# A change to a kernel

A Trainium2 kernel in raw Bass. Each change is traced through the code before it is run; then its result is given, and at the end why.

## The inputs

From the reference program:

~~~python
D_MODEL = 1024
BATCH = 1
SEQ = 512
DEPTH = 2
N_EVEN = (DEPTH + 1) // 2
N_ODD = DEPTH // 2
D_FF = 2816
MIX_WIDTH = D_MODEL
HALF = MIX_WIDTH // 2
CONV_WIDTH = 4
RG_WIDTH = HALF
RG_BLOCKS = 8
RG_BLK = RG_WIDTH // RG_BLOCKS
RG_C = 8.0
ML_HEADS = 4
ML_DH = HALF // ML_HEADS
ML_CHUNK = 64
ML_NORM_EPS = 1e-6
RK_WIDTH = HALF
RK_HEADS = 8
RK_DH = RK_WIDTH // RK_HEADS
RK_DECAY_LORA = 32
RK_A_LORA = 32
RK_G_LORA = 64
RK_NORM_EPS = 64e-5
GLA_HEADS = 4
GLA_DK = 64
GLA_DV = HALF // GLA_HEADS
GLA_GATE_LORA = 16
GLA_TAU = 16.0
GLA_CHUNK = 64
GLA_NORM_EPS = 1e-5
DEEPNORM_ALPHA = (2.0 * DEPTH) ** 0.25
DEEPNORM_BETA = (8.0 * DEPTH) ** -0.25
LN_EPS = 1e-5
EVEN_SIZES = (RG_WIDTH, RG_WIDTH, 2 * HALF, HALF, HALF, 2 * ML_HEADS)
EVEN_IN = sum(EVEN_SIZES)
RK_SIZES = (RK_WIDTH, RK_WIDTH, RK_WIDTH, RK_DECAY_LORA, RK_A_LORA, RK_G_LORA)
RK_IN = sum(RK_SIZES)
GLA_SIZES = (GLA_HEADS * GLA_DK, GLA_HEADS * GLA_DK, HALF, GLA_GATE_LORA, HALF)
GRID_W = 64
NA_KH = 8
def setup_inputs(seed=0):
    out = dict(first_inputs(seed))
    for name, value in second_inputs(seed + 1).items():
        if name != "x":
            out[name + "_2"] = value
    return out
def setup_inputs(seed=0):
    import zlib
    import numpy as np
    out = dict(_drawn_inputs(seed))
    spreads = {}
    factors = {'mem_norm_g_2': 2.716}
    for name, (base, spread) in spreads.items():
        noise = np.random.default_rng([zlib.crc32(name.encode()), seed]).standard_normal(out[name].shape)
        drawn = base * np.exp(spread * noise) if base else spread * noise
        out[name] = __import__('jax').numpy.asarray(drawn.astype(out[name].dtype))
    for name, factor in factors.items():
        out[name] = (out[name] * factor).astype(out[name].dtype)
    return out
~~~

## The kernel

This version passes the check below. Parts that the changes do not touch are left out, as marked.

~~~python
from contextlib import ExitStack, nullcontext
import numpy as np
import concourse.bass as bass
from concourse import mybir
from dataclasses import dataclass
F32 = mybir.dt.float32
F32R = mybir.dt.float32r
ALU = mybir.AluOpType
ACT = mybir.ActivationFunctionType
AX_X = mybir.AxisListType.X
P = 128
S = 512
# ... lines 13 to 22 left out
PRIME = 4
# ... lines 24 to 35 left out
    def __init__(self, sem, base=PRIME):
        self.sem, self.base = sem, base
    def at(self, n):
        return self.base + n
# ... lines 40 to 62 left out
    at = 0
# ... lines 64 to 102 left out
MEMORY_AHEAD = 2
# ... lines 104 to 120 left out
    at, out = 0, {}
# ... lines 122 to 130 left out
        at = start[name]
# ... lines 132 to 171 left out
    def wait(self, n=None):
# ... lines 173 to 193 left out
def program(nc, t):
# ... lines 195 to 198 left out
    with ctx:
        def sb(name, shape, dt=F32, scope=ctx):
            return scope.enter_context(nc.sbuf_tensor(name, shape, dt))
        signals = {}
        def signal(name):
            if name not in signals:
                signals[name] = Signal(ctx.enter_context(nc.semaphore(name)))
            return signals[name]
# ... lines 207 to 212 left out
        x_hi = sb("x_hi", [P, KT, S], F32R)
        x_lo = sb("x_lo", [P, KT, S], F32R)
# ... lines 215 to 221 left out
        bank = [two_banks[:, 0:S], two_banks[:, S:]]
        bank += [ctx.enter_context(nc.psum_tensor(f"bank{b}", [P, S], F32)) for b in range(2, 8)]
        const = {name: consts[:, n, :] if n < 2 else mixer_consts[:, n - 2, :] for n, name in enumerate(const_names)}
# ... lines 225 to 232 left out
        hi_ready, lo_ready, chunk_used = signal("hi_ready"), signal("lo_ready"), signal("chunk_used")
        psum_ready = signal("psum_ready")
        part_ready, part_free = signal("part_ready"), signal("part_free")
        half_psum, half_shifted, half_centred, half_squared, half_part, half_means, half_var, half_rstd = (
            [signal(f"{n}{p}") for p in range(2)]
            for n in ("half_psum", "half_shifted", "half_centred", "half_squared", "half_part", "half_means", "half_var",
                      "half_rstd"))
        zsum_ready, mean_ready, centred = signal("zsum_ready"), signal("mean_ready"), signal("centred")
        lead_scaled, lead_shifted, var_ready = signal("lead_scaled"), signal("lead_shifted"), signal("var_ready")
        square_ready, square_used, scale_ready = signal("square_ready"), signal("square_used"), signal("scale_ready")
        scaled, x_ready, split_ready = signal("scaled"), signal("x_ready"), signal("split_ready")
        act_ready, product_ready, rounded = signal("act_ready"), signal("product_ready"), signal("rounded")
        rest_ready, z_ready = signal("rest_ready"), signal("z_ready")
        bank_free = [signal("bank_free0"), signal("bank_free1")]
        dve_chain, act_chain = signal("dve_chain"), signal("act_chain")
        gates_ready, decay_ready, inflow_ready, state_ready = (
            signal(n) for n in ("gates_ready", "decay_ready", "inflow_ready", "state_ready"))
        qk_ready, vt_ready, vt_psum, rows_ready, frame_ready, u_ready = (
            signal(n) for n in ("qk_ready", "vt_ready", "vt_psum", "rows_ready", "frame_ready", "u_ready"))
        score_ready, weight_arg, weight_ready, floor_ready, masked = (
            signal(n) for n in ("score_ready", "weight_arg", "weight_ready", "floor_ready", "masked"))
        attended, h_ready, y_ready, pair_ready = (signal(n) for n in ("attended", "h_ready", "y_ready", "pair_ready"))
        corner_ready, corner_psum, corner_copied = (signal(n) for n in ("corner_ready", "corner_psum", "corner_copied"))
        mem_squared, mem_scaled, kv_used = signal("mem_squared"), signal("mem_scaled"), signal("kv_used")
        kv_values, kv_keys = signal("kv_values"), signal("kv_keys")
        mem_loaded = ctx.enter_context(nc.semaphore("mem_loaded"))
        kv_loaded = [ctx.enter_context(nc.semaphore(f"kv_loaded{n}")) for n in range(3)]
# ... lines 260 to 265 stand in the diff
        x_kept = nc.dram_tensor("x_kept", (P, KT, S), F32, kind="Internal").ap()
        x_stored = Signal(ctx.enter_context(nc.semaphore("x_stored")), 0)
        x_back = Signal(ctx.enter_context(nc.semaphore("x_back")), 0)
        gate_psum, branch_ready, o_rounded, o_ready = (signal(n) for n in ("gate_psum", "branch_ready", "o_rounded", "o_ready"))
        top_ready = signal("top_ready")
        block_hi, block_lo, block_used, block_sums = (signal(n) for n in ("block_hi", "block_lo", "block_used", "block_sums"))
        combined, first_copied = signal("combined"), signal("first_copied")
        t_raw, t_rounded, t_low = (signal(n) for n in ("t_raw", "t_rounded", "t_low"))
        bias_loaded = [Signal(ctx.enter_context(nc.semaphore(f"bias_loaded{n}")), 0) for n in range(2)]
        groups_loaded = [Signal(ctx.enter_context(nc.semaphore(f"groups_loaded{n}")), 0) for n in range(2)]
        stage_no = [0]
        def end_stage(**counts):
            for name, n in counts.items():
                signals[name].advance(n)
            stage_no[0] += 1
        def half(n0, i, u):
            return i + (n0 + u) // 2
        def fetch(sp, n0, i, u, size):
            c, s = i * 2 + (n0 + u), (n0 + u) % 2
            sp.wait_ge(lo_ready.sem, c + (PRIME - 1))
            sp.dma_start(raw[:, s, 0:size], t["weights"][c, :, 0:size]).then_inc(raw_loaded[s], 16)
# ... lines 287 to 291 left out
        def split_lo(dve, n0, i, u, size):
            c, s = i * 2 + (n0 + u), (n0 + u) % 2
            dve.wait_ge(hi_ready.sem, c + (PRIME + 1))
            dve.tensor_tensor(w_lo[:, s, 0:size], raw[:, s, 0:size], w_hi[:, s, 0:size].bitcast(F32),
                              ALU.subtract).then_inc(lo_ready.sem, 1)
# ... lines 297 to 317 left out
        def linear(pe, out, s, at, kts, hi, lo, first=True, last=True, group=True):
# ... lines 319 to 326 left out
        def warm(pe, b, n):
            for _ in range(n):
                pe.matmul(bank[b][:, :], const["identity"], X[:, 0, :], start=True, stop=True)
        def x_parts():
            return (lambda k: x_hi[:, k, :]), (lambda k: x_lo[:, k, :])
        first_raw = [ctx.enter_context(nc.semaphore(f"first_raw{q}")) for q in range(4)]
        c_next = [0]
        blocks = ExitStack()
        open_block = [None]
        def stage_block(joined=False):
            if not joined:
                blocks.close()
                open_block[0] = blocks.enter_context(nc.Block())
            return nullcontext(open_block[0])
        def quarter(w, q):
            return w.rearrange("p (v c) -> p v c", v=2)[:, :, 256 * q:256 * q + 256]
        with stage_block() as block:
            @block.sync
            def _(sp):
# ... lines 346 to 348 left out
                for q in range(4):
                    sp.dma_start(quarter(raw[:, 0, :], q), quarter(t["weights"][0], q)).then_inc(first_raw[q], 16)
# ... lines 351 to 379 left out
        def early_lo(dve, nb, c, v):
            dve.wait_ge(hi_ready.sem, PRIME + c + 1)
            dve.tensor_tensor(nb.early[v][1], raw[:, c % 2, :], nb.early[v][0].bitcast(F32),
                              ALU.subtract).then_inc(lo_ready.sem, 1)
# ... lines 384 to 389 left out
        def lead_vector(dve, n0, third=CHUNK):
            nb = norm[0]
            def centre(t, k):
                x = X[:, k, halves[t]]
                dve.tensor_tensor(x, x, bank[7 - t][:, 0:HS], ALU.subtract).then_inc(lead_shifted.sem, 1)
# ... lines 395 to 415 left out
        def lead_scalar(act, n0, third=CHUNK):
# ... lines 417 to 421 left out
            for t in range(2):
                for k in range(KT):
# ... lines 424 to 426 left out
                    act.activation(x_hi[:, k, halves[t]], x, ACT.Identity, bias=bias).then_inc(x_ready.sem, 1)
# ... lines 428 to 517 left out
        def centre_vector(dve, n, scale, b, before=BEFORE, shift=SHIFT):
# ... lines 519 to 629 left out
        def swiglu(l, which):
# ... lines 631 to 634 left out
            with scope:
# ... lines 636 to 684 left out
                with stage_block(True) as block:
# ... lines 686 to 932 left out
                    def _(dve):
# ... lines 934 to 973 left out
                        def sums(j, u, ms):
                            a, s1, s2, s3, s4 = raw_block(u, 2), *(sum_block(m) for m in range(4))
                            for m in ms:
                                if m == 0:
                                    if isinstance(j, int):
                                        dve.wait_ge(raw_loaded[(n0 + u) % 2], ((n0 + j) // 2 + 1) * 16)
                                    else:
                                        dve.wait_ge(raw_loaded[(n0 + u) % 2], (j - u) * 8 + ((n0 + u) // 2 + 1) * 16)
                                    if j is S0:
                                        dve.wait_ge(chunk_used.sem, PRIME + n0 + 2)
                                    else:
                                        dve.wait_ge(block_lo.sem, block_lo.at(-6 * S0 + 4) + (j - 1) * 6)
                                    ins = dve.tensor_tensor(s1, raw_block(u, 0), raw_block(u, 1), ALU.add)
                                elif m == 1:
                                    dve.wait_ge(block_sums.sem, block_sums.at(-4 * S0 + 1) + j * 4)
                                    ins = dve.tensor_tensor(s2, s1, a, ALU.subtract)
                                elif m == 2:
                                    ins = dve.tensor_tensor(s3, a, raw_block(u, 0), ALU.subtract)
                                else:
                                    dve.wait_ge(block_sums.sem, block_sums.at(-4 * S0 + 2) + j * 4)
                                    if j is not S0:
                                        dve.wait_ge(lo_ready.sem, j + (PRIME + n0))
                                    ins = dve.tensor_tensor(s4, raw_block(u, 3), s2, ALU.subtract)
                                ins.then_inc(block_sums.sem, 1)
# ... lines 998 to 1117 left out
        def part_of_output(pe, c0, i, kts, first):
            j, v = divmod(i, 2)
            c = c0 + j
            return linear(pe, bank[i][:, :], c % 2, (v * KT + kts[0]) * P, kts, *x_parts(), first=first, last=not first,
                          group=False)
        def mixer_out(l, begun, rest, ready):
# ... lines 1124 to 1127 left out
            with scope:
                nm = f"o{stage_no[0]}_"
                sq = sb(nm + "sq", [P, 2, S], F32, scope)
                sums = sb(nm + "sums", [P, 2, S], F32, scope)
# ... lines 1132 to 1220 left out
        def even_mixer(l):
            n0 = c_next[0]
            c_next[0] = n0 + EVEN_TILES // 2
            with ExitStack() as scope:
# ... lines 1225 to 1228 left out
                ucol = sb("ml_ucol", [P, S // P * 4], F32, scope)
                def at(kb, *shape, rows=P, of=arena):
                    n = int(np.prod(shape))
                    ap = of[0:rows, kb * 256:kb * 256 + n]
                    return ap.rearrange("p (a b) -> p a b", b=shape[-1])
                U = at(0, 4, S)
                QK = at(16, 8, S)
                O = at(40, 4, S)
                VT = at(48, S // P, S)
# ... lines 1238 to 1243 left out
        def even_project(n0, at, U, QK, O, VT, fr, stack, picks, middle, rate, ucol):
# ... lines 1245 to 1255 left out
            with stage_block(True) as block:
# ... lines 1257 to 1306 left out
                def _(act):
# ... lines 1308 to 1323 left out
                    for j in range(n):
# ... lines 1325 to 1333 left out
                        elif j == GATES:
# ... lines 1335 to 1338 left out
                            ins.then_inc(bank_free[j % 2].sem, 1)
                            act.wait_ge(bank_free[j % 2].sem, bank_free[j % 2].at(j // 2 + 1))
# ... lines 1341 to 1351 left out
                        elif j == RGG + 1:
                            leave(j, RG, 2, ACT.Gelu_apprx_tanh)
                            act.wait_ge(gates_ready.sem, gates_ready.at(4))
                            act.wait_ge(inflow_ready.sem, inflow_ready.at(1))
                            for k in range(4):
                                act.activation(TH[:, k, :], R[:, k, :], ACT.Tanh, scale=rate[:, k:k + 1]).then_inc(gates_ready.sem, 1)
                        elif j == VV:
                            leave(j, V, 0, ACT.Copy)
                            for k in range(4):
                                act.activation(E[:, k, :], R[:, k, :], ACT.Exp, scale=rate[:, 4 + k:5 + k]).then_inc(gates_ready.sem, 1)
# ... lines 1362 to 1366 left out
                        elif j == QKK + 1:
                            act.wait_ge(centred.sem, centred.at(1))
                            act.wait_ge(gates_ready.sem, gates_ready.at(16))
                            for st in range(NS):
                                act.wait_ge(vt_psum.sem, vt_psum.at(st + 1))
                                act.activation(VT[:, st, :], bank[4 + st][:, :], ACT.Copy).then_inc(vt_ready.sem, 1)
# ... lines 1373 to 1382 left out
                        elif j >= OO:
                            if j == OO:
                                silu(6)
                                silu(7)
                                act.wait_ge(y_ready.sem, y_ready.at(4))
                            leave(j, O, 2 * (j - OO), ACT.Sigmoid)
                @block.vector
                def _(dve):
                    ch = Chain(dve, dve_chain)
                    split = ahead(split_lo, dve, n0, n, 1)
                    def causal_conv(j, out, k, name, tiles, done):
# ... lines 1394 to 1408 left out
                        dve.sem_inc(bank_free[j % 2].sem, 1)
                    def rg_scan(k):
# ... lines 1411 to 1415 left out
                        dve.wait_ge(bank_free[0].sem, bank_free[0].at(3))
                        ch.wait()
                        dve.tensor_tensor(U[:, k, :], U[:, k, :], RG[:, k, :], ALU.mult).then_inc(y_ready.sem, 1)
                    lead_vector(dve, n0, KT * P)
                    for j in range(n):
# ... lines 1421 to 1424 left out
                        if j == 1:
                            lam = cols[:, col_at["rg_lambda"]:col_at["rg_lambda"] + 4]
                            ch.add(dve.tensor_scalar(rate[:, 4:8], lam, -1.0, 0.0, ALU.mult, ALU.max))
                            dve.wait_ge(decay_ready.sem, decay_ready.at(1))
# ... lines 1429 to 1433 left out
                            dve.tensor_scalar(rate[:, 0:4], rate[:, 0:4], 4.0, None, ALU.mult).then_inc(inflow_ready.sem, 1)
                        elif j == RGG:
# ... lines 1436 to 1439 left out
                            ch.add(dve.tensor_tensor(fr[:, 0, :], rows[:, 1, :], fr[:, 0, :], ALU.subtract))
# ... lines 1441 to 1443 left out
                            dve.tensor_tensor(fr[:, 2, :], rows[:, 0, :], fr[:, 1, :], ALU.subtract).then_inc(frame_ready.sem, 1)
                            dve.wait_ge(frame_ready.sem, frame_ready.at(1))
# ... lines 1446 to 1448 left out
                        elif j == RGG + 1:
                            ch.add(dve.memset(stack.bitcast(F32), 0.0))
                            for h in range(4):
                                ch.add(dve.tensor_copy(picks[:, h, :], const[f"pick{h}"][0:THREE]))
# ... lines 1453 to 1455 left out
                            ch.add(dve.tensor_tensor(fr[:, 0:2, :], fr[:, 3:5, :], stack[0:4].bitcast(F32), ALU.subtract))
# ... lines 1457 to 1460 left out
                            dve.tensor_tensor(stack[64:68], fr[:, 0:2, :], middle.bitcast(F32), ALU.subtract).then_inc(frame_ready.sem, 1)
                        elif j == VV:
                            dve.wait_ge(gates_ready.sem, gates_ready.at(4))
                            for k in range(4):
                                ch.add(dve.tensor_tensor(I[:, k, :], I[:, k, :], U[:, k, :], ALU.mult))
# ... lines 1466 to 1476 left out
                        if QKK <= j < OO:
                            causal_conv(j, QK, 2 * (j - QKK), "ml_conv", 8, qk_ready)
# ... lines 1479 to 1486 left out
            end_stage(bank_free0=7, bank_free1=6, psum_ready=4, act_chain=4, decay_ready=1, gates_ready=16, inflow_ready=1,
                      y_ready=4, u_ready=4, qk_ready=8, rows_ready=1, frame_ready=2, centred=1, vt_psum=NS + 1, vt_ready=NS,
                      dve_chain=6 * 8 + 3 + 6 + 9 + 4 + 8 + 4 * 3, **lead_counts())
        def mlstm(at, U, QK, O, VT, stack, picks, ucol):
            H4, ST = 4, S // P
            scale = float(P) ** -0.5
            W = [at(56 + 8 * m, ST, S) for m in range(2)]
            EM = at(88, 2, S)
            H = at(8, 2, S)
            sq, rs = at(32, 2, S), at(36, 2, S)
            def span(st):
# ... lines 1498 to 1508 stand in the diff
                            .then_inc(psum_ready.sem, 1)
# ... lines 1510 to 1566 stand in the diff
                        act.activation(e, e, ACT.Ln).then_inc(decay_ready.sem, 1)
                        act.wait_ge(decay_ready.sem, decay_ready.at(2 * h + 1))
                        act.activation(e, e, ACT.Exp, scale=-1.0).then_inc(decay_ready.sem, 1)
                    def square(h):
                        act.wait_ge(h_ready.sem, h_ready.at(h + 1))
                        act.wait_ge(square_used.sem, square_used.at(h - 1))
                        act.activation(sq[:, h % 2, :], H[:, h % 2, :], ACT.Square).then_inc(square_ready.sem, 1)
                    def factor(h):
                        r = rs[:, h % 2, :]
                        act.wait_ge(square_used.sem, square_used.at(h + 1))
                        act.wait_ge(y_ready.sem, y_ready.at(h - 1))
# ... lines 1578 to 1606 stand in the diff
                    ch = Chain(dve, dve_chain)
                    def weight_args(h):
# ... lines 1609 to 1633 stand in the diff
                    def gate(h):
                        hb = H[:, h % 2, :]
                        dve.wait_ge(scale_ready.sem, scale_ready.at(2 * h + 2))
                        ch.add(dve.scalar_tensor_tensor(out=hb, in0=hb, scalar=col("ml_norm_g", h), in1=rs[:, h % 2, :],
                                                        op0=ALU.mult, op1=ALU.mult))
# ... lines 1639 to 1656 stand in the diff
                    def low(h):
# ... lines 1658 to 1678 stand in the diff
            n0 = c_next[0]
            c_next[0] = n0 + ODD_TILES // 2
            with ExitStack() as scope:
                arena = sb("odd_arena", [P, 99 * 256], F32, scope)
                def at(kb, *shape, rows=P):
                    n = int(np.prod(shape))
                    ap = arena[0:rows, int(kb * 256):int(kb * 256) + n]
                    return ap if len(shape) == 1 else ap.rearrange("p (a b) -> p a b", b=shape[1])
                RK = at(0, 13, S)
                one_less = sb("rk_one_less", [P, 17], F32, scope)
# ... lines 1689 to 1693 left out
            mixer_out(l, 2, range(0, 4), split_ready)
        def gla(n0, at, RK, one_less, OG, lora, scan_reset):
            n = ODD_TILES // 2 - 2
            C, NB, H4 = 64, S // P, 4
            NC = S // C
# ... lines 1699 to 1704 left out
            VT = at(72, NB, S)
            K2T = at(80, 2, S)
            ST = at(84, NC + 1, 2 * P)
# ... lines 1708 to 1710 left out
            ident = const["identity"]
# ... lines 1712 to 1714 left out
            with stage_block(True) as block:
# ... lines 1716 to 1726 left out
                def _(pe):
                    def first_tile(j):
                        i, u, s = j // 2, j % 2, (n0 + j) % 2
                        pe.wait_ge(lo_ready.sem, PRIME + n0 + j + 1)
                        pe.wait_ge(bank_free[u].sem, bank_free[u].at(i))
# ... lines 1732 to 1737 left out
                    def gates():
                        pe.wait_ge(loads_done, loads.at(48))
                        pe.wait_ge(bank_free[0].sem, bank_free[0].at(1))
                        for k in range(2):
                            mm = pe.matmul(bank[4 + k][:, :], gB[:, k * P:(k + 1) * P], GD[:, :], start=True, stop=True)
                        mm.then_inc(psum_ready.sem, 1)
                    def turn_v(b):
                        if b >= 2:
                            pe.wait_ge(gates_ready.sem, gates_ready.at(1))
                        pe.wait_ge(bank_free[0].sem, bank_free[0].at(2))
                        pe.wait_ge(bank_free[1].sem, bank_free[1].at(2))
# ... lines 1749 to 1751 left out
                    def turn_k():
                        pe.wait_ge(decay_ready.sem, decay_ready.at(1))
# ... lines 1754 to 1760 left out
                    def scores(bb):
                        if bb:
                            pe.wait_ge(masked.sem, masked.at(1))
                        else:
                            pe.wait_ge(decay_ready.sem, decay_ready.at(3))
# ... lines 1766 to 1771 left out
                        mm.then_inc(score_ready.sem, 1)
                    def key_values(bb):
                        pe.wait_ge(vt_ready.sem, vt_ready.at(NB + 2))
                        if bb:
                            pe.wait_ge(masked.sem, masked.at(2))
# ... lines 1777 to 1786 left out
                    def two_heads(k):
                        pe.wait_ge(masked.sem, masked.at(2))
# ... lines 1789 to 1793 left out
                        for c in range(NC):
                            for r in range(2):
# ... lines 1796 to 1798 left out
                                if c == NC - 1:
                                    mm.then_inc(attended.sem, 1)
# ... lines 1801 to 1820 left out
                def _(act):
                    ch = Chain(act, act_chain)
                    split = ahead(split_hi, act, n0, n, 1)
                    def leave(j):
# ... lines 1825 to 1832 left out
                        ins.then_inc(bank_free[j % 2].sem, 1)
                    def copy_v(b):
                        act.wait_ge(vt_psum.sem, vt_psum.at(b + 1))
                        act.activation(VT[:, b, :], bank[(6, 7, 4, 5)[b]][:, :], ACT.Copy).then_inc(vt_ready.sem, 1)
                    def copy_head(h):
                        act.wait_ge(attended.sem, attended.at(h + 1))
# ... lines 1839 to 1968 left out
        def rwkv(n0, at, RK, one_less, OG, GO, lora, reset):
            C, NB = 64, S // P
            NC = S // C
# ... lines 1972 to 1976 left out
            strict, incl, low = masks[:, 0:P], masks[:, P:2 * P], masks[:, 2 * P:2 * P + 32]
# ... lines 1978 to 2008 left out
        def rwkv_features(n0, at, RK, one_less, KD, BI, BV, GO, last, masks, kappa, lora, reset):
# ... lines 2010 to 2177 left out
            end_stage(rows_ready=4, gates_ready=4, psum_ready=4, square_ready=4, square_used=4, product_ready=4,
                      attended=4, h_ready=4, scale_ready=8, scaled=4, frame_ready=4, decay_ready=4, r_scaled=4, rest_ready=4, gate_psum=2, mem_scaled=KT, kv_used=MEMORY_AHEAD, dve_chain=4 * 3, act_chain=4 * 2)
        def rwkv_solve(at, KD, BI, BD, low, OG, GO):
# ... lines 2181 to 2199 left out
            with stage_block() as block:
# ... lines 2201 to 2287 left out
                def _(act):
# ... lines 2289 to 2293 left out
                    def factor(h):
                        r = rs[:, h % 2, :]
                        act.wait_ge(square_used.sem, square_used.at(h + 1))
                        act.wait_ge(y_ready.sem, y_ready.at(h - 1))
                        act.activation(r, bank[6 + h % 2][:, :], ACT.Ln, bias=col("eps_gla")).then_inc(scale_ready.sem, 1)
                        act.wait_ge(scale_ready.sem, scale_ready.at(2 * h + 1))
                        act.activation(r, r, ACT.Exp, scale=-0.5).then_inc(scale_ready.sem, 1)
# ... lines 2301 to 2419 left out
        def rwkv_chunks(at, RK, KD, BI, BV, BD, last, strict, incl, half_centre, lora):
# ... lines 2421 to 2423 left out
            KDT, VT, BT, KT2, U, SA = (at(72 + 2 * n, S) for n in range(6))
            B2, K2, W1 = (at(84 + 2 * n, 4, P) for n in range(3))
            ST = at(90, NC + 1, 4 * 64)
# ... lines 2427 to 2443 left out
            with stage_block() as block:
                @block.tensor
                def _(pe):
# ... lines 2447 to 2454 left out
                    def variance(b, part):
                        if part == 0:
                            pe.wait_ge(square_ready.sem, square_ready.at(b + 1))
                        ks = slice(2 * part, 2 * part + 2)
                        mm = pe.matmul(wide_bank(NORM)[:, ks, :], const["half_mean"], RK[:, ks, tokens(b)], start=True, stop=True)
                        if part == 1:
                            mm.then_inc(square_used.sem, 1)
# ... lines 2462 to 2578 left out
                def _(act):
# ... lines 2580 to 2589 left out
                    def square(b):
                        act.wait_ge(y_ready.sem, y_ready.at(b + 1))
                        act.activation(RK[:, 0:4, tokens(b)], KD[:, :, tokens(b)], ACT.Square).then_inc(square_ready.sem, 1)
                    def factor(b):
                        rs = RK[:, 4:8, tokens(b)]
                        act.wait_ge(square_used.sem, square_used.at(b + 1))
                        act.activation(rs, wide_bank(NORM), ACT.Ln, bias=col("eps_rk")).then_inc(scale_ready.sem, 1)
                        act.wait_ge(scale_ready.sem, scale_ready.at(2 * b + 1))
                        act.activation(rs, rs, ACT.Exp, scale=-0.5).then_inc(scale_ready.sem, 1)
# ... lines 2599 to 2636 left out
                def _(pool):
# ... lines 2638 to 2648 left out
                    def low(b):
                        pool.wait_ge(rounded.sem, rounded.at(b + 1))
                        pool.tensor_tensor(x_lo[:, 0:4, tokens(b)], KD[:, :, tokens(b)], x_hi[:, 0:4, tokens(b)].bitcast(F32),
                                           ALU.subtract).then_inc(split_ready.sem, 1)
# ... lines 2653 to 2668 left out
                def _(dve):
# ... lines 2670 to 2677 left out
                    def gate(b):
                        ch.wait()
                        for k in range(4):
                            y = KD[:, k, tokens(b)]
                            ch.add(dve.scalar_tensor_tensor(out=y, in0=y, scalar=col("rk_ln_b", k), in1=BV[:, k, tokens(b)],
                                                            op0=ALU.add, op1=ALU.add))
                        dve.wait_ge(gates_ready.sem, gates_ready.at(b + 1))
                        ch.wait()
                        y = KD[:, :, tokens(b)]
                        dve.tensor_tensor(y, y, wide_bank(GATE), ALU.mult).then_inc(product_ready.sem, 1)
# ... lines 2688 to 2722 left out
            end_stage(y_ready=NB, score_ready=3 * NB, vt_psum=4 * NB, decay_ready=2 * NB, vt_ready=4 * NB,
                      masked=3 * NB, attended=3 * NB, u_ready=2 * NB, state_ready=NC * NB + 1, qk_ready=NC * NB,
                      h_ready=NC * NB, upper_ready=NC * NB, psum_ready=NC * NB, pair_ready=NB, rest_ready=NC * NB,
                      square_ready=NB, square_used=NB, scale_ready=2 * NB, gates_ready=NB, product_ready=NB, rounded=NB,
                      split_ready=NB, dve_chain=8 * NB)
# ... lines 2728 to 2734 left out
        def next_vector(dve, work, gain, l, acc, n0):
# ... lines 2736 to 2752 left out
            def low(t, k):
                h = halves[t]
                dve.wait_ge(rounded.sem, rounded.at(t * KT + k + 1))
                dve.scalar_tensor_tensor(out=x_lo[:, k, h], in0=X[:, k, h], scalar=of_next(gain, l, k),
                                         in1=x_hi[:, k, h].bitcast(F32), op0=ALU.mult,
                                         op1=ALU.subtract).then_inc(split_ready.sem, 1)
# ... lines 2759 to 2795 left out
        def next_scalar(act, work, gain, l, acc, n0):
            ln, nb = post[0] is None, post[0] or norm[0]
            def square(t, k):
                act.activation((work[:, k, :] if k else acc)[:, halves[t]], X[:, k, halves[t]], ACT.Square)\
                    .then_inc(square_ready.sem, 1)
# ... lines 2801 to 2968 left out
        FINISH = dict(square_ready=SPLIT, square_used=SPLIT - 1, z_ready=SPLIT)
# ... lines 2970 to 2973 left out
        def attention(l, work):
            n0 = c_next[0]
            NQ = 10
            with ExitStack() as scope:
                factor = sb(f"a{l}_factor", [P, S], F32, scope)
# ... lines 2979 to 3053 left out
        def attend(l, Q, KM, VM, o_hi, o_lo, work, factor):
            NP, NG = KT // 2, 12
# ... lines 3056 to 3084 left out
            with ExitStack() as scope:
# ... lines 3086 to 3097 left out
                G = [X[:, k, :] for k in range(KT)] + [Q[:, QB + k, :] for k in range(6)]
# ... lines 3099 to 3120 left out
                with stage_block() as block:
# ... lines 3122 to 3360 left out
                    def _(dve):
# ... lines 3362 to 3421 left out
                        def merge(n):
# ... lines 3423 to 3434 left out
                            gate = G[3 * n:3 * n + 3]
# ... lines 3436 to 3515 left out
                end_stage(vt_psum=NT, vt_ready=NT, score_ready=2 * NU, psum_ready=NU, u_ready=N2, masked=N2, attended=N2,
                          top_ready=2 * N2, weight_ready=2 * N2, scaled=2 * N2, y_ready=KT, o_rounded=N2,
                          o_ready=N2, gate_psum=3 * KT // 2, gates_ready=3 * KT, act_ready=KT, branch_ready=NP, rounded=KT,
                          split_ready=KT, frame_ready=NP - 1, pair_ready=KT, state_ready=KT, h_ready=KT, dve_chain=2 * N2, **FINISH)
                post[0] = nb
        def conv_ffn(l, work):
# ... lines 3522 to 3524 left out
            with ExitStack() as scope:
# ... lines 3526 to 3528 left out
                factor, acc = FACTOR, sum_tile
# ... lines 3530 to 3736 left out
        for st in stages:
# ... lines 3738 to 3748 left out
        at = 64 * (b % 2)
# ... lines 3750 to 3760 left out
        at = np.broadcast_to(kr - r + 7, seen.shape), np.where(seen, key - col + 15, 0)
# ... lines 3762 to 3800 left out
~~~

## The check

Each version is built for the chip and then run in the instruction-level simulator with its race detector on. The run must end, and the outputs must be finite and agree with the reference within bounds. A version can fail by a data race, a semaphore race, a deadlock, NaN or inf, wrong values, a read of memory that it has not written, or a refusal by the build. The simulator fills memory that was never written with NaN and refuses most reads of bytes that still belong to an earlier tile.

## Change 1, to the kernel above

~~~diff
--- before.py
+++ after.py
@@ -260,6 +260,7 @@
         kv_stored = ctx.enter_context(nc.semaphore("kv_stored"))
         kv_kept = nc.dram_tensor("kv_kept", (DEPTH, 2, P, 512), F32, kind="Internal").ap()
         inverse_ready, upper_ready = signal("inverse_ready"), signal("upper_ready")
+        den_ready = signal("den_ready")
         columns_zero = signal("columns_zero")
         pool_zero, r_scaled = signal("pool_zero"), signal("r_scaled")
         conv_a, conv_b = signal("conv_a"), signal("conv_b")
@@ -1498,11 +1499,11 @@
                 return slice(st * P, S)
             def score_at(st):
                 return bank[min(st, 2)][:, span(st)] if st < 3 else bank[2][:, 0:P]
-            with stage_block() as block:
+            with stage_block(True) as block:
                 @block.tensor
                 def _(pe):
                     def frame(h):
-                        pe.wait_ge(weight_arg.sem, weight_arg.at(h))
+                        pe.wait_ge(weight_arg.sem, weight_arg.at(ST * h))
                         pe.wait_ge(floor_ready.sem, floor_ready.at(h))
                         pe.matmul(bank[6][:, :], picks[:, h, :], stack[:, 0, :], start=True, stop=True)
                         pe.matmul(bank[7][:, :], picks[:, h, :], stack[:, 1, :], start=True, stop=True)\
@@ -1510,57 +1511,57 @@
                     def scores(h):
                         pe.wait_ge(inflow_ready.sem, inflow_ready.at(ST * h))
                         for st in range(ST):
-                            mm = pe.matmul(score_at(st), QK[:, 4 + h, st * P:(st + 1) * P], QK[:, h, span(st)],
-                                           start=True, stop=True)
-                        mm.then_inc(score_ready.sem, 1)
+                            pe.matmul(score_at(st), QK[:, 4 + h, st * P:(st + 1) * P], QK[:, h, span(st)],
+                                      start=True, stop=True).then_inc(score_ready.sem, 1)
                     def sums(h):
+                        pe.wait_ge(gates_ready.sem, gates_ready.at(h))
+                        for st in range(ST):
+                            pe.wait_ge(masked.sem, masked.at(ST * h + st + 1))
+                            mm = pe.matmul(bank[5][:, span(st)], const["ones"], W[h % 2][:, st, span(st)],
+                                           start=st == 0, stop=st == ST - 1)
+                        mm.then_inc(den_ready.sem, 1)
                         pe.wait_ge(h_ready.sem, h_ready.at(h))
                         for st in range(ST):
-                            pe.wait_ge(masked.sem, masked.at(ST * h + st + 1))
-                            pe.matmul(bank[4][:, span(st)], VT[:, st, h * P:(h + 1) * P], W[h % 2][:, st, span(st)],
-                                      start=st == 0, stop=st == ST - 1)
-                            mm = pe.matmul(bank[5][:, span(st)], const["ones"], W[h % 2][:, st, span(st)],
+                            mm = pe.matmul(bank[4][:, span(st)], VT[:, st, h * P:(h + 1) * P], W[h % 2][:, st, span(st)],
                                            start=st == 0, stop=st == ST - 1)
                         mm.then_inc(attended.sem, 1)
                     def variance(h):
                         pe.wait_ge(square_ready.sem, square_ready.at(h + 1))
                         pe.wait_ge(scale_ready.sem, scale_ready.at(2 * h - 1))
                         pe.matmul(bank[3][:, :], const["mean_p"], sq[:, h % 2, :], start=True, stop=True).then_inc(square_used.sem, 1)
+                    pe.wait_ge(frame_ready.sem, frame_ready.at(0))
                     frame(0)
+                    for u in range(2):
+                        pe.wait_ge(bank_free[u].sem, bank_free[u].at(0))
                     scores(0)
-                    for h in range(H4 + 1):
-                        if h + 1 < H4:
-                            frame(h + 1)
-                        if h == H4:
-                            pe.wait_ge(split_ready.sem, split_ready.at(4))
-                            part_of_output(pe, c_next[0], 1, range(0, 4), True)
-                        if h < H4:
-                            sums(h)
-                        if h:
-                            variance(h - 1)
-                        if h == H4:
-                            pe.wait_ge(lo_ready.sem, PRIME + c_next[0] + 2)
-                            pe.wait_ge(inflow_ready.sem, inflow_ready.at(ST * H4))
-                            part_of_output(pe, c_next[0], 2, range(0, 4), True)
-                            pe.wait_ge(scale_ready.sem, scale_ready.at(2 * H4 - 1))
-                            part_of_output(pe, c_next[0], 3, range(0, 4), True)
+                    frame(1)
+                    for h in range(H4):
+                        sums(h)
                         if h + 1 < H4:
                             scores(h + 1)
-                        if h == H4 - 1:
+                        else:
                             pe.wait_ge(lo_ready.sem, PRIME + c_next[0] + 1)
                             pe.wait_ge(split_ready.sem, split_ready.at(4))
-                            part_of_output(pe, c_next[0], 0, range(0, 4), True)
+                            for i in range(2):
+                                part_of_output(pe, c_next[0], i, range(0, 4), True)
+                        variance(h)
+                        if h + 2 < H4:
+                            frame(h + 2)
+                    pe.wait_ge(lo_ready.sem, PRIME + c_next[0] + 2)
+                    part_of_output(pe, c_next[0], 2, range(0, 4), True)
+                    pe.wait_ge(scale_ready.sem, scale_ready.at(2 * H4 - 1))
+                    part_of_output(pe, c_next[0], 3, range(0, 4), True)
                 @block.scalar
                 def _(act):
                     def weights(h):
+                        for st in range(ST):
+                            act.wait_ge(weight_arg.sem, weight_arg.at(ST * h + st + 1))
+                            w = W[h % 2][:, st, span(st)]
+                            act.activation(w, w, ACT.Exp, scale=-1.0).then_inc(weight_ready.sem, 1)
+                    def floor(h):
                         act.wait_ge(psum_ready.sem, psum_ready.at(h + 1))
                         act.wait_ge(h_ready.sem, h_ready.at(h - 1))
                         act.activation(EM[:, h % 2, :], bank[7][:, :], ACT.Exp, scale=-1.0).then_inc(floor_ready.sem, 1)
-                        act.wait_ge(weight_arg.sem, weight_arg.at(h + 1))
-                        for st in range(ST):
-                            w = W[h % 2][:, st, span(st)]
-                            ins = act.activation(w, w, ACT.Exp, scale=-1.0)
-                        ins.then_inc(weight_ready.sem, 1)
                     def over_den(h):
                         e = EM[:, h % 2, :]
                         act.wait_ge(gates_ready.sem, gates_ready.at(h + 1))
@@ -1578,29 +1579,29 @@
                         act.activation(r, bank[3][:, :], ACT.Ln, bias=col("eps_ml")).then_inc(scale_ready.sem, 1)
                         act.wait_ge(scale_ready.sem, scale_ready.at(2 * h + 1))
                         act.activation(r, r, ACT.Exp, scale=-0.5).then_inc(scale_ready.sem, 1)
+                    def round_u(k):
+                        act.activation(x_hi[:, k, :], U[:, k, :], ACT.Copy).then_inc(x_ready.sem, 1)
                     def round_y(h):
                         act.wait_ge(y_ready.sem, y_ready.at(h + 1))
                         act.activation(x_hi[:, 4 + h, :], H[:, h % 2, :], ACT.Copy).then_inc(rounded.sem, 1)
+                    c = c_next[0] + 1
                     act.preload_act_table_set(LOG_EXP)
-                    weights(0)
-                    for k in range(4):
-                        act.activation(x_hi[:, k, :], U[:, k, :], ACT.Copy).then_inc(x_ready.sem, 1)
-                    c = c_next[0] + 1
-                    for h in range(H4 + 1):
-                        if 2 <= h < H4:
-                            round_y(h - 2)
+                    for h in range(2):
+                        weights(h)
+                        floor(h)
+                        for k in range(2):
+                            round_u(2 * h + k)
+                    for h in range(H4):
+                        over_den(h)
                         if h:
-                            square(h - 1)
-                        if h == H4 - 1:
+                            round_y(h - 1)
+                        square(h)
+                        factor(h)
+                        if h + 2 < H4:
+                            weights(h + 2)
+                            floor(h + 2)
+                        elif h == H4 - 2:
                             split_hi(act, c - c % 2, 0, c % 2, CHUNK)
-                        elif h == H4:
-                            round_y(h - 2)
-                        if h + 1 < H4:
-                            weights(h + 1)
-                        if h < H4:
-                            over_den(h)
-                        if h:
-                            factor(h - 1)
                     round_y(H4 - 1)
                 @block.vector
                 def _(dve):
@@ -1609,25 +1610,26 @@
                         dve.wait_ge(psum_ready.sem, psum_ready.at(h + 1))
                         dve.wait_ge(attended.sem, attended.at(h - 1))
                         for st in range(ST):
-                            ins = dve.tensor_scalar(W[h % 2][:, st, span(st)], bank[6][:, span(st)],
-                                                    ucol[:, st * 4 + h:st * 4 + h + 1], 0.0, ALU.subtract, ALU.max)
-                        ins.then_inc(weight_arg.sem, 1)
+                            dve.tensor_scalar(W[h % 2][:, st, span(st)], bank[6][:, span(st)],
+                                              ucol[:, st * 4 + h:st * 4 + h + 1], 0.0, ALU.subtract, ALU.max)\
+                                .then_inc(weight_arg.sem, 1)
                     def weigh(h):
-                        dve.wait_ge(score_ready.sem, score_ready.at(h + 1))
-                        dve.wait_ge(weight_ready.sem, weight_ready.at(h + 1))
                         for st in range(ST):
+                            dve.wait_ge(score_ready.sem, score_ready.at(ST * h + st + 1))
+                            dve.wait_ge(weight_ready.sem, weight_ready.at(ST * h + st + 1))
                             w = W[h % 2][:, st, span(st)]
                             dve.scalar_tensor_tensor(out=w, in0=score_at(st), scalar=scale, in1=w, op0=ALU.mult, op1=ALU.mult)\
                                 .then_inc(inflow_ready.sem, 1)
                     def denominator(h):
                         e = EM[:, h % 2, :]
-                        dve.wait_ge(attended.sem, attended.at(h + 1))
+                        dve.wait_ge(den_ready.sem, den_ready.at(h + 1))
                         dve.wait_ge(floor_ready.sem, floor_ready.at(h + 1))
                         ch.add(dve.tensor_tensor(e, bank[5][:, :], e, ALU.max))
                         ch.wait()
                         dve.scalar_tensor_tensor(out=e, in0=bank[5][:, :], scalar=-1.0, in1=e, op0=ALU.mult,
                                                  op1=ALU.max).then_inc(gates_ready.sem, 1)
                     def divide(h):
+                        dve.wait_ge(attended.sem, attended.at(h + 1))
                         dve.wait_ge(decay_ready.sem, decay_ready.at(2 * h + 2))
                         dve.wait_ge(rest_ready.sem, rest_ready.at(h - 1))
                         dve.tensor_tensor(H[:, h % 2, :], bank[4][:, :], EM[:, h % 2, :], ALU.mult).then_inc(h_ready.sem, 1)
@@ -1639,18 +1641,22 @@
                         ch.wait()
                         dve.tensor_tensor(hb, hb, O[:, h, :], ALU.mult).then_inc(y_ready.sem, 1)
                     c = c_next[0] + 1
+                    dve.wait_ge(y_ready.sem, y_ready.at(0))
+                    dve.wait_ge(bank_free[1].sem, bank_free[1].at(0))
                     weight_args(0)
+                    weigh(0)
+                    weight_args(1)
                     for h in range(H4):
-                        weigh(h)
-                        if h >= 2:
-                            gate(h - 2)
+                        denominator(h)
+                        if h:
+                            gate(h - 1)
+                        divide(h)
                         if h + 1 < H4:
-                            weight_args(h + 1)
-                        else:
+                            weigh(h + 1)
+                        if h + 2 < H4:
+                            weight_args(h + 2)
+                        elif h == H4 - 2:
                             split_lo(dve, c - c % 2, 0, c % 2, CHUNK)
-                        denominator(h)
-                        divide(h)
-                    gate(H4 - 2)
                     gate(H4 - 1)
                 @block.gpsimd
                 def _(pool):
@@ -1658,21 +1664,21 @@
                         pool.wait_ge(rounded.sem, rounded.at(h + 1))
                         pool.tensor_tensor(x_lo[:, 4 + h, :], H[:, h % 2, :], x_hi[:, 4 + h, :].bitcast(F32),
                                            ALU.subtract).then_inc(rest_ready.sem, 1)
-                    for h in range(H4 + 1):
-                        if h < H4:
-                            for st in range(ST):
-                                pool.wait_ge(inflow_ready.sem, inflow_ready.at(ST * h + st + 1))
-                                d = W[h % 2][:, st, st * P:(st + 1) * P]
-                                pool.affine_select(out=d, in_=d, pattern=[[1, P]], compare_op=ALU.is_ge, fill=0.0,
-                                                   base=0, channel_multiplier=-1).then_inc(masked.sem, 1)
-                            pool.wait_ge(x_ready.sem, x_ready.at(h + 1))
-                            pool.tensor_tensor(x_lo[:, h, :], U[:, h, :], x_hi[:, h, :].bitcast(F32), ALU.subtract)\
-                                .then_inc(split_ready.sem, 1)
+                    for h in range(H4):
+                        for st in range(ST):
+                            pool.wait_ge(inflow_ready.sem, inflow_ready.at(ST * h + st + 1))
+                            d = W[h % 2][:, st, st * P:(st + 1) * P]
+                            pool.affine_select(out=d, in_=d, pattern=[[1, P]], compare_op=ALU.is_ge, fill=0.0,
+                                               base=0, channel_multiplier=-1).then_inc(masked.sem, 1)
+                        pool.wait_ge(x_ready.sem, x_ready.at(h + 1))
+                        pool.tensor_tensor(x_lo[:, h, :], U[:, h, :], x_hi[:, h, :].bitcast(F32), ALU.subtract)\
+                            .then_inc(split_ready.sem, 1)
                         if h >= 2:
                             low(h - 2)
+                    low(H4 - 2)
                     low(H4 - 1)
-            end_stage(psum_ready=H4, score_ready=H4, weight_arg=H4, weight_ready=H4, inflow_ready=ST * H4, floor_ready=H4,
-                      masked=ST * H4, attended=H4, gates_ready=H4, decay_ready=2 * H4, h_ready=H4,
+            end_stage(psum_ready=H4, score_ready=ST * H4, weight_arg=ST * H4, weight_ready=ST * H4, inflow_ready=ST * H4, floor_ready=H4,
+                      masked=ST * H4, attended=H4, gates_ready=H4, decay_ready=2 * H4, h_ready=H4, den_ready=H4,
                       square_ready=H4, square_used=H4, scale_ready=2 * H4, y_ready=H4, rounded=H4, x_ready=4, rest_ready=H4,
                       split_ready=4, dve_chain=2 * H4)
         def odd_mixer(l):
~~~

### Trace

1. The diff, in order:
 - It adds the signal `den_ready`.
 - `stage_block()` becomes `stage_block(True)`, which joins the projection's block.
 - `frame` waits on `weight_arg.at(ST * h)`. `scores` increments `score_ready` per st, on banks 0, 1 and 2.
 - `sums` does bank 5 first (`den_ready`), then bank 4 (`attended`). The PE order is rewritten with waits on `frame_ready.at(0)` and `bank_free[u].at(0)`.
 - ScalarE: `weights` per st, `floor` split off, `round_u`, and a new loop order.
 - VectorE: `weight_arg` per st, `weigh` waits per st, `denominator` on `den_ready`, `divide` on `attended`, and a new order with two entry waits.
 - Pool: `low(H4 - 2)` moves after the loop. `end_stage` gets counts of 16 for three signals and 4 for `den_ready`.

2. Is anything of the projection still open when this stage starts? Tiles run j = 0..12 (`bank_free0=7, bank_free1=6`). ScalarE copies V out of banks 4..7 at `QKK + 1`. It later runs `silu(6)`, `silu(7)`, waits on `y_ready.at(4)` and leaves tile `OO`. PE waits on both `bank_free` signals at base, so all 13 leaves are in before `scores(0)`. That covers banks 0 to 3 and, through ScalarE's FIFO, QK and VT. `frame(0)` writes banks 6 and 7 earlier than that. Its cover is the wait for the last projection tile's split, if `split_hi` runs one tile ahead as `ahead(..., 1)` suggests; the loop body lines are left out. The stack is covered by `frame_ready.at(0)`.

3. Does `round_u` overwrite `x_hi` while PE still projects from it? It follows `weights(0)`, which needs `weight_arg.at(1)`, then `psum_ready.at(1)`, then `frame(0)`. That matmul is behind tile 12 on PE, and the Trainium skill (TensorE page) says matmuls complete in program order. Closed. W at 56..71, EM at 88..91 and sq at 32..35 lie over scratch whose layout is left out. VectorE's entry waits on `y_ready.at(0)` and `bank_free[1].at(0)` stand before its first W write.

4. Counts. `weight_arg` gets 4 per head. `frame(1)` waits for 4, `frame(2)` for 8, `frame(3)` for 12, and `weights(3)` ends on 16. `score_ready`, `weight_ready` and `inflow_ready` reach 16; `den_ready` reaches 4. `end_stage` advances by the same numbers. `rest_ready` is still 4: `low(0)`, `low(1)` in the loop, `low(2)`, `low(3)` after it. They agree.

5. Does the new order lock up? For h=0, VectorE runs `weight_args(0)`, `weigh(0)`, `weight_args(1)`; the last needs psum 2 from `frame(1)`, which needs `weight_arg` 4 and `floor_ready` 1. Both are available. `denominator(0)` needs `den_ready` 1, after masks 1..4 from Pool. `divide(0)` needs `attended` 1 and decay 2. PE then runs `scores(1)` (inflow 4), `variance(0)`, `frame(2)`.
 Middle trip h=2: `divide(2)` needs `rest_ready.at(1)`. Pool's `low(0)` comes after the masks of head 2, fed by `weigh(2)` issued at h=1. ScalarE's `factor(2)` needs `variance(2)`, which stands behind `scores(3)` (inflow 12). Met.
 Last: `divide(3)` needs `rest_ready.at(2)`, and `low(1)` follows masks 13..16, fed by `weigh(3)` at h=2. `split_hi` on ScalarE after `factor(2)` and `split_lo` on VectorE after `weigh(3)` feed `lo_ready` for the second output chunk. No cycle is found.

6. Buffer reuse. `weight_args(2)` rewrites `W[0]` after `attended.at(1)`; bank 4 matmuls now come last, after bank 5, so that wait covers both readers. `floor(2)` rewrites `EM[0]` after `h_ready.at(1)`. Bank 5 for head 1 waits on `gates_ready.at(1)`, set by the last read of bank 5. Bank 4 waits on `h_ready`. `variance(1)` waits on `scale_ready.at(1)`, the Ln that read bank 3. Output parts 0 and 1 into banks 0 and 1 follow `sums(3)`, whose `masked.at(16)` follows every `weigh`. Part 3 waits on `scale_ready.at(7)`. These close.

7. Do the per-st score increments keep PE and VectorE apart in PSUM? `score_at` gives st=0 bank 0 [0:512], st=1 bank 1 [128:512], st=2 bank 2 [256:512], and st=3 `bank[2][:, 0:P]`, bank 2 [0:128]. Tiles 2 and 3 share bank 2 on all 128 partitions. The old code incremented once, after st=3, and `weigh` waited for it before any read. Now PE increments after st=2 and issues st=3 into bank 2 with no wait between. VectorE at st=2 waits on `score_ready.at(4 * h + 3)` and `weight_ready.at(4 * h + 3)`, then reads bank 2 [256:512].

8. Could another wait order that read after PE's fourth matmul? `weight_ready` for that tile comes from `weight_args` and the exponential, neither behind `scores(h)`. For h=1, `weigh(1)` follows `divide(0)`, which needs `attended.at(1)`, signalled before PE starts `scores(1)`. In the other direction, the fourth matmul waits only on `inflow_ready.at(4 * h)`. For head 0 that is the base value; for head 1 it is 4, both below this head's third product. Nothing orders the pair, on any head.

9. Does separation by columns excuse it? The Trainium skill (PSUM page) says a TensorE write and a VectorE read in one bank and quadrant collide even on disjoint columns, and asks for guarding by bank and quadrant. All four quadrants are shared. Timing does not close it either: VectorE's two earlier tiles may delay the third read, but PE's products of the same head run at the same pace, so overlap is possible.

10. Weighing. The join of blocks is guarded by explicit entry waits as far as printed, the counts agree, and no deadlock appears. The one open fault is the unordered pair in bank 2: PE's st=3 write against VectorE's st=2 read, recurring for each head. The values would be unaffected if columns alone counted, so the outcome rests on the bank rule. The forecast is a race of the bank-conflict kind, first met at head 0.

Verdict before the run: it fails with a data race (chance of passing: 32 in 100).

### Result

The version failed with a data race.

~~~text
PsumBankConflict: PSUM bank conflict (core 0): DVE READ(bank2) and the earlier PE WRITE(bank2) both use PSUM bank 2, partitions 0-31, and nothing orders them: the earlier instruction is PE instruction #3037 and engine DVE is only synchronized with PE instructions through #3036.
Prior Instruction I-4484 :  PE Matmult out=[dt.float32@bank2_set:[[512, 128], [1, 128]]] in=[dt.float32@even_arena_set+4480:[[23808, 128], [1, 128]], dt.float32@even_arena_set+6528:[[23808, 128], [1, 128]]] start_tensor_calc=True stop_tensor_calc=True tile_size=(128, 128) tile_position=(0, 0)  update:S[score_ready]++1
Current Instruction I-4760 : DVE TensorScalarPtr wait:S[weight_ready]>=7 out=[dt.float32@even_arena_set+15616:[[23808, 128], [1, 256]]] in=[dt.float32@bank2_set+256:[[512, 128], [1, 256]], 0.08838834764831845, dt.float32@even_arena_set+15616:[[23808, 128], [1, 256]]] op0=AluOpType.mult reverse0=False op1=AluOpType.mult reverse1=False apply_transpose=False is_tensor_scalar_addr=False is_scalar_tensor_tensor=True is_tensor_tensor_scan=False negate_second_output=False  update:S[inflow_ready]++1
~~~

## Trying a fix

Steps 7 and 8 found this fault. The message's DVE read with `weight_ready` >= 7 is head 0, st=2; PE instruction #3037 is the st=3 score. `weigh` must wait for all four scores before either bank 2 tile; banks 0 and 1 keep their single counts.

~~~diff
--- before.py
+++ after.py
@@ -1616,5 +1616,5 @@
                     def weigh(h):
                         for st in range(ST):
-                            dve.wait_ge(score_ready.sem, score_ready.at(ST * h + st + 1))
+                            dve.wait_ge(score_ready.sem, score_ready.at(ST * h + (st + 1 if st < 2 else ST)))
                             dve.wait_ge(weight_ready.sem, weight_ready.at(ST * h + st + 1))
                             w = W[h % 2][:, st, span(st)]
~~~

At st=2 and st=3 the wait now covers the fourth score, so both reads of bank 2 follow PE's last write there, on every head. PE's four scores wait on nothing from the same head's `weigh`, so no cycle arises, and all counts stay. The remaining risk is a second fault behind the first: the joined block's scratch reuse rests partly on left-out lines, though the run passed the entry. The later hand-overs trace as ordered, so a pass is likely. Chance of passing: 83 in 100.

The patched version passed the check.

The run confirms that the longer wait clears the reported conflict and that no second fault hid behind it in the simulator; the patched version was not run on a chip. The patch cures the fault. It gives up only the overlap of the st=2 read with PE's fourth product, which was the conflict itself; st=3 waits for the same count as before. The per-tile signals and the joined block stay.

## Why change 1 failed

The deciding rule is the Trainium skill's, on its PSUM page: guard by bank and quadrant, not by address. By that page an actual overlap on a chip raises `PSUM_COLLISION` and mostly gives wrong read data, even on disjoint columns. Whether the two overlap in time here was not run.

The kernel before the change used the same banks, but its single increment came after the fourth matmul, and `weigh` waited for it before any read.

The trace in hindsight. The forecast was right. Step 7 decided it, by placing tiles 2 and 3 in bank 2 and finding the wait one increment short. Steps 8 and 9 closed the other orderings and the column argument.

Step 9's "run at the same pace" is a guess about timing that the finding does not need. Step 2's cover for `frame(0)` on banks 6 and 7 rests on left-out lines.

The message confirms head 0, as step 10 expected. The patched version's pass supports the joined block, the counts and the absence of deadlock in the simulator, since its only edit is the `score_ready` wait; it also supports that the writes of `frame(0)` to banks 6 and 7 are ordered, but not that step 2's cover is what orders them, since those lines stay unprinted.

To carry over. When one completion increment for a group of matmuls is split into one per matmul, map each output to its PSUM bank. A read by another engine must be ordered against every matmul that writes its bank and quadrant, even where the columns are disjoint: either the reader waits for the last of them, or the matmuls that come after its wait themselves wait for the read.
